# A change to a kernel

A Trainium2 kernel in raw Bass. Each change is traced through the code before it is run; then its result is given, and at the end why.

## The inputs

From the reference program:

~~~python
D_MODEL = 1024
BATCH = 1
SEQ = 256
DEPTH = 2
HEAD_DIM = 64
RET_HEADS = 4
FOX_HEADS = 4
RWKV_HEADS = 4
RET_W = RET_HEADS * HEAD_DIM
FOX_W = FOX_HEADS * HEAD_DIM
RWKV_W = RWKV_HEADS * HEAD_DIM
RET_CHUNK = 128
FOX_BLOCK = 128
ROPE_BASE = 10000.0
DECAY_LORA = 64
AAA_LORA = 64
GATE_LORA = 128
N_BRANCH = 3
D_FF = -(-(8 * D_MODEL) // (3 * 256)) * 256
NORM_EPS = 1e-6
RET_GN_EPS = 1e-5
RWKV_GN_EPS = 64e-5
RET_COLS = 4 * RET_W
FOX_COLS = 3 * FOX_W + FOX_HEADS
RWKV_COLS = 3 * RWKV_W + DECAY_LORA + AAA_LORA + GATE_LORA
GATE_COLS = N_BRANCH * D_MODEL
IN_COLS = RET_COLS + FOX_COLS + RWKV_COLS + GATE_COLS
GRID_W = 64
NQ_A = 4
NKV_A = 2
NQ_B = 4
NKV_B = 2
NH_C = 4
NQ_D = 4
NKV_D = 2
DIFF_DIM = HEAD_DIM // 2
BRANCH_W = 4 * HEAD_DIM
D_MIX = 4 * BRANCH_W
D_IN = (2 * NQ_A + 2 * NKV_A) * HEAD_DIM + (2 * NQ_B + 2 * NKV_B) * HEAD_DIM + 4 * NH_C * HEAD_DIM + (2 * NQ_D + 2 * NKV_D) * 2 * DIFF_DIM
Q_BLOCK = 128
WINDOW = 128
NA_KH = 8
NA_KW = 16
EPS = 1e-6
def setup_inputs(seed=0):
    out = dict(first_inputs(seed))
    for name, value in second_inputs(seed + 1).items():
        if name != "x":
            out[name + "_2"] = value
    return out
def setup_inputs(seed=0):
    import zlib
    import numpy as np
    out = dict(_drawn_inputs(seed))
    spreads = {}
    factors = {'ret_gn': 5.982,
     'fox_q_norm': 8.0,
     'fox_k_norm': 8.0,
     'rwkv_k_k': 8.0,
     'rwkv_k_a': 5.208,
     'rwkv_gn': 5.814,
     'norm_g_2': 6.055,
     'qn_a_2': 8.0,
     'kn_a_2': 8.0,
     'sink_b_2': 8.0,
     'rpb_c_2': 8.0,
     'lam_k1_2': 2.983,
     'lam_q2_2': 6.989,
     'lam_k2_2': 8.0,
     'subln_d_2': 8.0,
     'final_g_2': 2.783}
    for name, (base, spread) in spreads.items():
        noise = np.random.default_rng([zlib.crc32(name.encode()), seed]).standard_normal(out[name].shape)
        drawn = base * np.exp(spread * noise) if base else spread * noise
        out[name] = __import__('jax').numpy.asarray(drawn.astype(out[name].dtype))
    for name, factor in factors.items():
        out[name] = (out[name] * factor).astype(out[name].dtype)
    return out
~~~

## The kernel

This version passes the check below. Parts that the changes do not touch are left out, as marked.

~~~python
from contextlib import ExitStack
import numpy as np
import concourse.bass as bass
from concourse import mybir
F32 = mybir.dt.float32
F32R = mybir.dt.float32r
ALU = mybir.AluOpType
ACT = mybir.ActivationFunctionType
AX = mybir.AxisListType
P = 128
D = 1024
KT = D // P
S = 256
NT = S // P
DEPTH = 2
HD = 64
# ... lines 17 to 24 left out
RING = 6
# ... lines 26 to 104 left out
BRANCHES = [1, 0, 2]
# ... lines 106 to 109 left out
IN_STARTS = [RWKV0 + 256 * g for g in range(4)] + [256 * g for g in range(7)] + [GATE0 + 256 * m for m in GATE_ORDER]
TABLES = {n: v.shape[1] for n, v in constant_tables().items()}
# ... lines 112 to 118 stand in the diff
N_EARLY = sum(list(TABLES.values())[:N_EARLY])
def seen(t, causal):
    return (slice(0, P), slice(P, P + S))[t] if causal else slice(t * S, t * S + S)
def put(ap, at, n):
    dims = [list(d) for d in ap.ap]
    dims.insert(at, [0, n])
    return bass.AP(tensor=ap.tensor, offset=ap.offset, ap=dims)
class Signal:
    def __init__(self, ctx, nc, name, per, step=1, credit=0):
        self.sem = ctx.enter_context(nc.semaphore(name)) if isinstance(name, str) else name
        self.per, self.step, self.credit = per, step, credit
    def after(self, layer, k):
        return self.sem, layer * (self.per * self.step) + (k + self.credit) * self.step
# ... lines 132 to 134 left out
def build(nc, x_in, w_in, w_fox, lora_w, p_all, w_out, w_gate_up, w_down, cols, vec1, mu, w_in2, w_out2,
          vec2, rpb, tables, out):
    with ExitStack() as ctx:
        def sb(name, shape):
            return ctx.enter_context(nc.sbuf_tensor(name, shape, F32))
        def sig(name, per, step=1, credit=0):
            return Signal(ctx, nc, name, per, step, credit)
        bank = [ctx.enter_context(nc.psum_tensor(f"bank{b}", [P, 512], F32)) for b in range(8)]
# ... lines 143 to 148 left out
        ring = sb("ring", [P, RING, 2048])
# ... lines 150 to 156 left out
        table = sb("table", [P, N_TABLES])
        scratch_at = -(-nc.sbuf_base // 32) * 32
        scratch = sb("scratch", [P, 14336])
# ... lines 160 to 171 left out
        gate = arena[:, 0:6144].rearrange("p (m s) -> p m s", m=24)
# ... lines 173 to 183 left out
        root = sb("root", [P, S])
# ... lines 185 to 197 left out
        high2 = [(*in_high, in_third), (in_high[0], in_third, in_high[1])]
# ... lines 199 to 204 left out
        x_low = nc.alloc_sbuf_tensor_at("x_low", [P, KT, S], F32R, offset=x_at)
# ... lines 206 to 214 left out
        st = small[:, 16:512]
# ... lines 216 to 218 left out
        x_in_s = sig("x_first_half_in", 0, 16)
# ... lines 220 to 228 left out
        ring_in2 = [Signal(ctx, nc, ring_in[s].sem, U2[s], 16, credit=DEPTH * U1[s]) for s in range(RING)]
# ... lines 230 to 236 left out
        norms = Norm()
        in_hi = sig("in_high_done", 23)
        in_hi2 = goes_on(in_hi, G2)
# ... lines 240 to 244 left out
        first_in = sig("first_tables_in", 0, 16)
# ... lines 246 to 251 left out
        g_out = sig("g_out", 23)
# ... lines 253 to 346 left out
        gt_n = sig("gates_scaled", 6)
# ... lines 348 to 357 left out
        b_full = goes_on(g_full, G2)
        b_out = goes_on(g_out, G2)
# ... lines 360 to 370 left out
        b_mix = goes_on(rt_pc, 4)
# ... lines 372 to 377 left out
        rpb_in = sig("rpb_in", 1, 16)
# ... lines 379 to 385 stand in the diff
        r_t1, r_rot, r_t2 = (a.rearrange("p (t c) -> p t c", t=NT) for a in carve(10752, 1024, 1024, 1024))
# ... lines 387 to 390 left out
        fx, f_sp, f_c = (st[:, 400 + 8 * i:408 + 8 * i].rearrange("p (t h) -> p t h", t=NT) for i in range(3))
# ... lines 392 to 398 left out
        a_y = carve(13824, 512)[0]
        gT = a_y.rearrange("p (k s) -> p k s", k=2)
# ... lines 401 to 442 left out
        b_eg_t = carve(9728, 512)[0]
        b_t2 = carve(10240, 512)[0]
# ... lines 445 to 465 left out
        def _(sp):
            sp.dma_start(fresh[:, 0:4], x_in[:, 0:4]).then_inc(x_in_s.sem, 16)
            def load(signals, free, s, view, source):
                for f in free:
                    sp.wait_ge(*f)
                sp.dma_start(view, source).then_inc(signals[s].sem, 16)
# ... lines 472 to 475 left out
            for l in range(DEPTH):
                ll = slice(l, l + 1)
                for n in range(len(IN_STARTS)):
                    free = [g_full.after(l, n - 3)] if n >= 4 else [ffn_before(l, n)] if l else []
                    if l == 0 and n == 0:
# ... lines 481 to 484 left out
                        sp.dma_start(fresh[:, 4:8], x_in[:, 4:8]).then_inc(x_in_b.sem, 16)
# ... lines 486 to 492 left out
                    if n == 1:
                        sp.dma_start(w_f[:].rearrange("p k n -> p (k n)"), tile(w_fox[ll])).then_inc(wf_in.sem, 16)
                    if n == 4:
                        sp.dma_start(vec[:, 0:N_VEC1], vec1[ll].broadcast_to([P, N_VEC1])).then_inc(vec_in.sem, 16)
# ... lines 497 to 499 left out
                        sp.dma_start(w_mu, mu[ll].broadcast_to([P, 1024])).then_inc(mu_in.sem, 16)
# ... lines 501 to 503 left out
                for q, free in ((0, g_full.after(l, 22)), (1, g_full.after(l, 23)), (3, g_full.after(l, 23)), (2, mg.after(l, 4))):
                    s = SLOT1[26 + q]
                    load(ring_in, [free], s, ring[:, s, :], tile(w_out[ll, q]))
                def ffn_loads(it, half, free):
                    b = 3 * half
                    load(ring_in, [free[0]], b, ring[:, b, :], block_tile(w_gate_up, ll, it, 0))
                    load(ring_in, [free[1]], b + 1, ring[:, b + 1, :], block_tile(w_gate_up, ll, it, 1))
                    load(ring_in, [free[2]], b + 2, ring[:, b + 2, :], block_tile(w_down, ll, it, 0))
                def two_before(it):
                    return [w_lo[part].after(l, it - 1) for part in range(3)]
                ffn_loads(0, 0, [mg.after(l, 8), mg.after(l, 12), wo.after(l, KT)])
                ffn_loads(1, 1, [wo.after(l, KT), wo_half.after(l, 1), wo_half.after(l, 1)])
                with sp.Fori(0, FF_IT // 2 - 1) as j:
# ... lines 517 to 519 left out
            for l in range(DEPTH):
                ll = slice(l, l + 1)
                for n in range(G2):
                    if n < 4:
                        free = [ffn_before(DEPTH, n) if l == 0 else b_full.after(l - 1, G2) if n == 0 else wo2.after(l - 1, 1 + SLOT2[G2:].index(n))]
                    else:
                        free = [b_full.after(l, n - 3)]
                    load(ring_in2, free, SLOT2[n], ring[:, SLOT2[n], :], tile(w_in2[ll, n]))
                    if n == 4:
                        sp.wait_ge(*norms.summed.after(2 * DEPTH + l, 1))
                        sp.dma_start(vec[:, 0:N_VEC2], vec2[ll].broadcast_to([P, N_VEC2])).then_inc(vec2_in.sem, 16)
                    if n == 7:
                        sp.dma_start(bias_raw.rearrange("p t h r c -> p (t h r c)"), tile(rpb[ll])).then_inc(rpb_in.sem, 16)
# ... lines 533 to 542 stand in the diff
            def sum_squares(e):
                pe.wait_ge(*norms.folded.after(e, 1))
# ... lines 545 to 554 left out
            def spread_last():
                pe.wait_ge(*norms.root.after(FINAL, 1))
# ... lines 557 to 560 left out
            def split_operands(n, l=None):
                return (in_high[n % 2] if l is None else high2[l][n % 3]), in_low[n % 4]
            def token_major(w, out, t):
                for k in range(KT):
                    h = [v[:, k, t * P:(t + 1) * P] for v in (h_high, x_low)]
                    for i, (a, b) in enumerate(passes(h, [v[:, k, :] for v in w])):
                        last = mm(out, a, b, start=k == 0 and i == 0, stop=k == KT - 1 and i == 2)
                return last
            def half_pair(n, t, e, l=None, blocks=range(4)):
                w = [v[:].rearrange("p k n -> p (k n)").rearrange("p (k n) -> p k n", k=4) for v in split_operands(n, l)]
                for k in blocks:
                    c = n % 2 * 4 + k
                    if e is not None and n < 2 and t == 0 and k % 2 == 0:
                        pe.wait_ge(*norms.low.after(e, c // 2 + 1))
                    h = [v[:, c, t * P:(t + 1) * P] for v in (h_high, x_low)]
                    for i, (a, b) in enumerate(passes(h, [v[:, k, :] for v in w])):
# ... lines 577 to 583 left out
            def begin(n):
                w_high, w_low = (v[:].rearrange("p k n -> p (k n)").rearrange("p (k n) -> p k n", k=4) for v in split_operands(n))
                def part(h, w, k):
                    for t in range(NT):
                        last = mm(bank[t][:], h[:, 4 * n + k, t * P:(t + 1) * P], w[:, k, :],
                                  start=n == 0 and k == 0 and w is w_high and h is h_high, stop=n == 1 and k == 3 and w is w_low)
                    return last
                for half in range(2):
                    pe.wait_ge(*norms.high.after(0, 2 * n + half + 1))
# ... lines 593 to 599 stand in the diff
                for half in range(2):
                    pe.wait_ge(*(first_lo.after(0, n + 1) if half == 0 else in_lo.after(0, n + 1)))
                    for k in (2 * half, 2 * half + 1):
                        last = part(h_high, w_low, k)
                last.then_inc(g_full.sem, 1)
            def group(l, g):
                pe.wait_ge(*in_lo.after(l, g + 1))
                if g >= 4 and g % 2 == 0:
                    pe.wait_ge(*g_out.after(l, g - 2))
# ... lines 609 to 614 left out
            def fill(l, first, end):
                for n in range(first, end):
                    g, half, k2 = 11 + n // 4, n // 2 % 2, n % 2
                    if n % 4 == 0:
                        pe.wait_ge(*in_lo.after(l, g + 1))
                        pe.wait_ge(*g_out.after(l, 10 if g == 12 else g - 3))
                    for k in range(4 * k2, 4 * k2 + 4):
                        w = [v[:, k, half * P:(half + 1) * P] for v in split_operands(g)]
                        for i, (a, b) in enumerate(passes(w, (h_high[:, k, :], x_low[:, k, :]))):
# ... lines 624 to 935 left out
            def merge(l, i, blocks=range(4)):
# ... lines 937 to 941 left out
                for f2 in blocks:
                    n = 4 * i + f2
                    if n < 4:
                        pe.wait_ge(*g_out.after(l, 20 + n))
# ... lines 946 to 971 left out
            def ffn(l):
                e = 2 * l + 1
                def gate_up(it, half, first=False):
                    for part in range(2):
                        pe.wait_ge(*w_lo[part].after(l, it + 1))
                        w = [w_split[part][:, e, :].rearrange("p (k n) -> p k n", k=KT) for e in range(2)]
                        for f in range(2):
                            for k in range(KT):
                                if first and part == 0 and f == 0 and k % 2 == 0:
                                    pe.wait_ge(*norms.low.after(e, k // 2 + 1))
# ... lines 982 to 1018 left out
            for l in range(DEPTH):
                if l == 0:
                    begin(0)
                    begin(1)
                    pe.wait_ge(first_in.sem, 16)
# ... lines 1024 to 1104 left out
            def piece(l, n, blocks=range(KT)):
                if n >= 2 * G2:
# ... lines 1107 to 1115 left out
                    def part(m, k, a, b, stop=False):
                        return mm(bank[m // 2][:, m % 2 * S:(m % 2 + 1) * S], w[a][:, k, m * P:(m + 1) * P], m_[b][:, k, :],
                                  start=False, stop=stop)
# ... lines 1119 to 1149 left out
                if t == 1 and blocks.stop >= 4:
                    last.then_inc(b_full.sem, 1)
            def turn(l, base, jobs, ready, nready):
                pe.wait_ge(*ready.after(l, nready))
                for n, pieces in enumerate(jobs):
                    for i, piece in enumerate(pieces):
                        last = tp(bank[4 + n][:, i * P:(i + 1) * P], piece, ident)
                    last.then_inc(b_tp.sem, 1)
            def rows(n, w=HD):
                return slice(n % (P // w) * w, n % (P // w) * w + w)
# ... lines 1160 to 1163 left out
            for l in range(DEPTH):
                for n in range(10):
                    piece(l, n)
# ... lines 1167 to 1170 left out
                piece(l, 10)
                def attend(n, items, v, free, after):
                    scores, weigh, values = attention(l, att, 4 * n, 4 * n, items, 1, v, free)
# ... lines 1174 to 1181 stand in the diff
                    scores(2, 3)
                    weigh(1)
                    piece(l, p + 2)
                    values(0)
                    if n == 1:
                        piece(l, p + 3, range(2))
                    weigh(2)
                    piece(l, p + 3, range(2, 4) if n == 1 else range(KT))
# ... lines 1190 to 1192 left out
                    piece(l, p + 4)
# ... lines 1194 to 1201 left out
                piece(l, 26)
                scores(2, 3)
                weigh(0)
                piece(l, 27)
# ... lines 1206 to 1232 left out
            for t in range(NT):
                last = mm(bank[6][:, 4 * t:4 * t + 4], root[:, t * P:(t + 1) * P], tab["ones"][:, 0:4], start=True, stop=True)
# ... lines 1235 to 1237 left out
        def _(act):
            f = nc.scalar.activation
            def norm(e, source, save=None):
                for j in range(4):
# ... lines 1242 to 1244 left out
                    for k in (2 * j, 2 * j + 1):
                        last = f(h_high[:, k, :], source[:, k, :], ACT.Copy, scale=gain[:, e, k:k + 1])
# ... lines 1247 to 1250 left out
            def sums(e):
                act.wait_ge(*norms.summed.after(e, 1))
                f(sumsq, bank[4][:, 0:8].rearrange("p (t c) -> p t c", t=NT)[:, :, 0], ACT.Copy).then_inc(norms.sums.sem, 1)
            def scaled(to, source, scale):
                for t in range(NT):
                    last = f(to[:, t], source[:, t], ACT.Copy, scale=scale[:, t:t + 1])
                return last
# ... lines 1258 to 1263 stand in the diff
            def fetch_x(l, saved, back):
                act.wait_ge(*saved.after(l, 1))
                act.dma_start(x[:], x_kept).then_inc(back.sem, 16)
            def out_high(l, q, half=None):
                s = SLOT1[26 + q]
                act.wait_ge(*ring_in[s].after(l, SLOT1[:26 + q].count(s) + 1))
                c = slice(0, 2) if half is None else slice(half, half + 1)
                f(wo_high[q][:, c, :], ring[:, s, :].rearrange("p (k n) -> p k n", k=2)[:, c, :], ACT.Copy).then_inc(wo_hi.sem, 1)
            def merged_high(l, f2):
                act.wait_ge(*mg_out.after(l, 9 + f2))
                f(mT_high[:, 2 * f2:2 * f2 + 2, :], mT[:, 2 * f2:2 * f2 + 2, :], ACT.Copy).then_inc(mt_hi.sem, 1)
            def group(l, g, split=True):
# ... lines 1276 to 1280 left out
                if g == 1:
                    act.wait_ge(*norms.root.after(2 * l, 1))
                b = bank[g % 4][:].rearrange("p (t c) -> p t c", t=2)
                if g < PAIRED1:
                    if g % 2:
                        to = rw[:, :, (g - 1) * 256:(g + 1) * 256] if g < 4 else rf[:, :, (g - 5) * 256:(g - 3) * 256]
                        for t in range(NT):
                            last = f(to[:, t], bank[(g - 1 + t) % 4][:], ACT.Copy, scale=rstd_x[:, t:t + 1])
# ... lines 1289 to 1291 left out
                        last.then_inc(g_out.sem, 2)
                elif g < 11:
                    scaled(rf[:, :, (g - 4) * 256:(g - 3) * 256], b, rstd_x).then_inc(g_out.sem, 1)
                else:
                    m = 2 * GATE_ORDER[g - 11]
                    f(gate[:, m:m + 2, :], b, ACT.Copy).then_inc(g_out.sem, 1)
# ... lines 1298 to 1301 left out
            def gate_tanh(l, i):
                act.wait_ge(*gt_n.after(l, 2 * i + 2))
                g_ = gate[:, 16 - 8 * i:24 - 8 * i, :]
                f(g_, g_, ACT.Tanh, scale=0.5).then_inc(gt.sem, 1)
            def y_copy(l, b, tp_s, to, from_bank, done, scale=1.0):
                act.wait_ge(*tp_s.after(l, b + 1))
                f(to, from_bank[:].rearrange("p (c s) -> p c s", c=2), ACT.Copy, scale=scale).then_inc(done.sem, 1)
            def attention(l, a, i0, b0, comps, source, causal=False, sink=False):
                def exps(n):
# ... lines 1311 to 1321 left out
                    if sink:
                        last = f(st[:, 204 + 2 * n:206 + 2 * n], nmax[:, (i0 + n) * 2:(i0 + n) * 2 + 2], ACT.Exp, bias=v2("sink")[:, n:n + 1])
                    last.then_inc(a.ex.sem, 1)
                def copy(h):
                    act.wait_ge(*a.tp.after(l, b0 + h + 1))
                    w = seen(1, causal).stop
# ... lines 1328 to 1334 stand in the diff
            def first_high(j):
                act.wait_ge((x_in_s, x_in_b)[j // 2].sem, 16)
                for k in (2 * j, 2 * j + 1):
                    last = f(h_high[:, k, :], fresh[:, k, :], ACT.Copy, scale=gain[:, 0, k:k + 1])
# ... lines 1339 to 1341 left out
            first = ring[:, 0, :].rearrange("p (k n) -> p k n", k=KT)
            act.wait_ge(*ring_in[0].after(0, 1))
            f(in_high[0][:, 4:8, :], first[:, 4:8, :], ACT.Copy).then_inc(in_hi.sem, 1)
            first_high(2)
            first_high(3)
            second = ring[:, 1, :].rearrange("p (k n) -> p k n", k=KT)
            act.wait_ge(second_half_in.sem, 16)
            f(in_high[1][:, 0:4, :], second[:, 0:4, :], ACT.Copy).then_inc(second_hi.sem, 1)
            act.wait_ge(*ring_in[1].after(0, 1))
            f(in_high[1][:, 4:8, :], second[:, 4:8, :], ACT.Copy).then_inc(in_hi.sem, 1)
# ... lines 1352 to 1354 left out
            for l in range(DEPTH):
# ... lines 1356 to 1358 left out
                f(f_parts, bank[6][:, 0:S], ACT.Copy).then_inc(f_parted.sem, 1)
# ... lines 1360 to 1378 left out
                f(w_g, bank[4][:], ACT.Copy).then_inc(rl_g.sem, 1)
# ... lines 1380 to 1386 left out
                f(w_f3[:, 0:16], bank[6][:, 0:16], ACT.Copy).then_inc(rw_fc.sem, 1)
# ... lines 1388 to 1408 left out
                exps, copy = attention(l, fox, 0, 0, 1, lambda n: a_s[:, n % 2, :], causal=True)
# ... lines 1410 to 1420 left out
                f(yT[:, 1], bank[7][:].rearrange("p (c s) -> p c s", c=2), ACT.Copy, scale=0.5).then_inc(y_T.sem, 1)
                y_copy(l, 0, y_tp, yT[:, 0], bank[6], y_T, 0.25)
                for t in range(NT):
                    for i, to in enumerate((m_art, m_bk)):
                        act.wait_ge(*rt_tp.after(l, 2 * t + i + 1))
                        f(to[t], bank[4 + 2 * t + i][:].rearrange("p (a b s) -> p a b s", a=2, b=2), ACT.Copy).then_inc(rt_T.sem, 1)
# ... lines 1427 to 1477 left out
                def high(part, it, half, use, used=None, pair=None):
                    act.wait_ge(*ring_in[3 * half + part].after(l, use + (FFN_BASE[3 * half + part] + 1)))
                    if used is not None:
                        act.wait_ge(*used)
                    f(w_split[part if pair is None else pair][:, 0, :], ring[:, 3 * half + part, :], ACT.Copy).then_inc(w_hi[part].sem, 1)
# ... lines 1483 to 1511 left out
            def pair_out(l, g):
                act.wait_ge(*b_full.after(l, g + 2))
# ... lines 1514 to 1516 left out
            def next_high(l, g):
                act.wait_ge(*b_full.after(l, g + 1))
                in_split2(l, g + 3)
# ... lines 1520 to 1528 left out
            for l in range(DEPTH):
# ... lines 1530 to 1534 left out
                act.wait_ge(*norms.root.after(2 * DEPTH + l, 1))
                pair_out(l, 0)
                act.wait_ge(*b_ss.after(l, 1))
                f(st[:, 112:124], st[:, 100:112], ACT.Sqrt, scale=1.0 / HD, bias=eps6).then_inc(b_rs.sem, 1)
                next_high(l, 2)
                act.wait_ge(*b_lam.after(l, 1))
                f(st[:, 200:202], st[:, 200:202], ACT.Exp).then_inc(b_lame.sem, 1)
# ... lines 1542 to 1547 left out
                def out_high(q):
                    s = SLOT2[G2 + q]
                    act.wait_ge(*ring_in2[s].after(l, SLOT2[:G2 + q].count(s) + 1))
                    f(o2_high[q][:], ring[:, s, :].rearrange("p (k n) -> p k n", k=2), ACT.Copy).then_inc(o2_hi.sem, 1)
                def mixed_high(n):
                    act.wait_ge(*b_mT.after(l, n + 1))
                    f(mix_high[n][:], mixT[n], ACT.Copy).then_inc(mx_hi.sem, 1)
# ... lines 1555 to 1558 left out
                exps, copy = attention(l, att, 0, 0, 1, lambda n: bank[4 + n % 2])
# ... lines 1560 to 1563 left out
                next_high(l, 5)
                copy(0)
                copy(1)
                exps(2)
                exps(3)
                copy(2)
                next_high(l, 6)
                copy(3)
# ... lines 1572 to 1575 left out
                exps, copy = attention(l, att, 4, 4, 1, lambda n: a_s[:, n % 2, :], sink=True)
# ... lines 1577 to 1579 left out
                copy(0)
                copy(1)
                mixed_high(0)
                next_high(l, 7)
# ... lines 1584 to 1591 stand in the diff
                act.wait_ge(*b_out.after(l, 10))
                gate_sigmoid(l, 2304)
                act.wait_ge(*bias_ok.after(l, 2))
                out_high(0)
                exps, copy = attention(l, att, 8, 8, 1, lambda n: a_s[:, n % 2, :])
# ... lines 1597 to 1600 left out
                copy(0)
                copy(1)
# ... lines 1603 to 1605 left out
                copy(2)
                copy(3)
                turned(l, 6, 256, 32 ** -0.5)
                out_high(1)
                act.wait_ge(*b_full.after(l, G2))
                scaled(z2[:, :, (G2 - 1) * 256:G2 * 256], bank[(G2 - 1) % 4][:].rearrange("p (t c) -> p t c", t=2), rstd_x)\
                    .then_inc(b_out.sem, 1)
                fetch_x(l, x_saved2, x_back2)
                mixed_high(2)
# ... lines 1615 to 1633 stand in the diff
                f(b_t2, bank[7][:], ACT.Square).then_inc(b_lame.sem, 1)
                act.wait_ge(*b_dss.after(l, 1))
                f(st[:, 236:244], st[:, 228:236], ACT.Sqrt, scale=1.0 / HD, bias=eps6).then_inc(b_drs.sem, 1)
                if l + 1 < DEPTH:
                    in_split2(l + 1, 0)
                y_copy(l, 3, b_mtp, mix_high[3][:], bank[7], mx_hi, 0.5)
                if l + 1 < DEPTH:
                    act.wait_ge(*wo2.after(l, 3))
                    in_split2(l + 1, 1)
                if l + 1 < DEPTH:
                    norm(2 * DEPTH + l + 1, fresh, x_saved2)
                else:
# ... lines 1646 to 1649 left out
                    f(root[:], bank[4][:, 0:S], ACT.Copy).then_inc(last_parted.sem, 1)
                    act.wait_ge(*norms.summed.after(FINAL, 1))
                    f(sumsq, bank[6][:, 0:8].rearrange("p (t c) -> p t c", t=NT)[:, :, 0], ACT.Sqrt, scale=1.0 / (32 * D), bias=eps6)\
                        .then_inc(norms.sums.sem, 1)
# ... lines 1654 to 1660 stand in the diff
            tt, ts, cp, red = nc.vector.tensor_tensor, nc.vector.tensor_scalar, nc.vector.tensor_copy, nc.vector.tensor_reduce
            stt, rec = nc.vector.scalar_tensor_tensor, nc.vector.reciprocal
            fence = dve.drain
            def norm(e, add, source, low):
                def low_part(j):
                    dve.wait_ge(*norms.high.after(e, j + 1))
                    for k in (2 * j, 2 * j + 1):
                        last = stt(low[:, k, :], source[:, k, :], gain[:, e, k:k + 1], h_high[:, k, :].bitcast(F32),
                                   ALU.mult, ALU.subtract)
                    last.then_inc(norms.low.sem, 1)
                for j in range(4):
                    add(j)
                    if j and low is not None:
                        low_part(j - 1)
                if low is not None:
# ... lines 1676 to 1683 left out
            def diagonal(e):
                dve.wait_ge(*norms.root.after(e, 1))
# ... lines 1686 to 1688 left out
            def spread(e):
                dve.wait_ge(*norms.spread.after(SPREADS.index(e), 1))
                cp(root[:], bank[5][:, 0:S]).then_inc(norms.spread_out.sem, 1)
                fence()
            def in_split2(l, n):
                dve.wait_ge(*in_hi2.after(l, n + 1))
                tt(in_low[n % 4][:], ring[:, n % 4, :].rearrange("p (k n) -> p k n", k=KT), high2[l][n % 3][:].bitcast(F32),
                   ALU.subtract).then_inc(in_lo2.sem, 1)
            def half_split2(l, n, half):
                dve.wait_ge(*in_hi2.after(l, n + 1))
# ... lines 1699 to 1710 left out
            def in_split(l, n, high, low):
                dve.wait_ge(*high.after(l, n + 1))
                tt(in_low[n % 4][:], ring[:, n % 4, :].rearrange("p (k n) -> p k n", k=KT), in_high[n % 2][:].bitcast(F32),
                   ALU.subtract).then_inc(low.sem, 1)
# ... lines 1715 to 1815 left out
            def first_low_part(j):
# ... lines 1817 to 1819 left out
                last.then_inc(norms.low.sem, 1)
# ... lines 1821 to 1834 left out
            for l in range(DEPTH):
                fold(2 * l)
                dve.wait_ge(*wf_in.after(l, 1))
                tt(w_f32[:, :, 0:NH], w_f[:], put(gain[:, 2 * l, :], 2, NH), ALU.mult).then_inc(f_gain.sem, 1)
                in_split(l, 2, in_hi, in_lo)
                if l == 0:
                    dve.wait_ge(first_in.sem, 16)
# ... lines 1842 to 1844 left out
                def projected_low(i):
                    dve.wait_ge(*g_out.after(l, 2 * i + 2))
# ... lines 1847 to 1890 left out
                dve.wait_ge(*g_out.after(l, 6))
# ... lines 1892 to 1897 left out
                for i, (to, n) in enumerate(((w_lw, "w0"), (w_a, "a0"))):
                    dve.wait_ge(*rl_mm.after(l, i + 1))
                    tt(rows4(to), rows4(bank[6 + i][:]), put(v1(n), 1, NT), ALU.add).then_inc(rl_z.sem, 1)
# ... lines 1901 to 1934 left out
                dve.wait_ge(*g_out.after(l, 10))
                fq = rf[:, :, FOX0:FOX0 + 2 * W4]
                head_sums(heads(rows4(f_n)), heads(fq), st[:, 0:16].rearrange("p (t h) -> p t h", t=NT)).then_inc(fox_ss.sem, 1)
# ... lines 1938 to 1952 left out
                y8, c8 = bank[4][:].rearrange("p (g c) -> p g c", c=HD), r_c.rearrange("p (g c) -> p g c", c=HD)
# ... lines 1954 to 1959 left out
                head_sums(r_y.rearrange("p (g c) -> p g c", c=HD), c8, st[:, 32:40]).then_inc(ret_var.sem, 1)
# ... lines 1961 to 1970 left out
                attention(l, fox, 0, 4, 1, lambda n: tab["causal"], causal=True, between={3: lambda: half_split(l, 14, 0)},
                          splits={3: lambda l: half_split(l, 14, 1)})
# ... lines 1973 to 1978 left out
                def merged(n):
# ... lines 1980 to 1985 left out
                    g_, acc = (gate[:, 8 * c + 2 * f2:8 * c + 2 * f2 + 2, :] for c in (b, BRANCHES[0]))
                    if i == 0:
                        stt(g_, g_, 1.0, src, ALU.add, ALU.mult).then_inc(mg_out.sem, 1)
# ... lines 1989 to 2061 left out
                def variance(t):
                    head_sums(w_c2.rearrange("p (h c) -> p h c", h=NH), heads_of(t), st[:, 88 + 8 * t:92 + 8 * t]).then_inc(rt_ysq.sem, 1)
                def third_gates():
                    dve.wait_ge(*g_out.after(l, 23))
                    for half in range(2):
                        g_ = gate[:, 4 * half:4 * half + 4, :]
                        tt(g_, g_, put(root[:], 1, 4), ALU.mult).then_inc(gt_n.sem, 1)
# ... lines 2069 to 2112 left out
                def low(part, it, half, pair=None):
                    dve.wait_ge(*w_hi[part].after(l, it + 1))
                    w = w_split[part if pair is None else pair]
                    tt(w[:, 1, :], ring[:, 3 * half + part, :], w[:, 0, :].bitcast(F32), ALU.subtract)\
                        .then_inc(w_lo[part].sem, 1)
# ... lines 2118 to 2177 left out
                norm(2 * l + 2, fed, fresh, x_low)
            for l in range(DEPTH):
                for n in range(1 if l else 2, 3):
                    in_split2(l, n)
                fold(2 * DEPTH + l)
                for n in range(3, 5):
                    in_split2(l, n)
                def qk6(c0):
                    return z2[:, :, c0:c0 + 384].rearrange("p t (h c) -> p t h c", c=HD)
                def silu_gate(l, n, c0):
                    dve.wait_ge(*b_eg.after(l, n))
                    return stt(rows4(b_eg_t), rows4(b_eg_t), 1.0, z2[:, :, c0:c0 + W4], ALU.add, ALU.mult)
                def gate_ready(l, n, c0):
                    silu_gate(l, n, c0).then_inc(b_mix.sem, 1)
# ... lines 2192 to 2198 left out
                def out_low(q, k):
                    dve.wait_ge(*o2_hi.after(l, q + 1))
                    tt(o2_low[q][:, k], ring[:, SLOT2[G2 + q], k * D:(k + 1) * D], o2_high[q][:, k].bitcast(F32), ALU.subtract)\
                        .then_inc(o2_lo.sem, 1)
# ... lines 2203 to 2211 stand in the diff
                head_sums(q_t1, qk6(0), a12).then_inc(b_ss.sem, 1)
                dve.wait_ge(*vec2_in.after(l, 1))
                q0, k0 = VEC2["lam_q1"][0], VEC2["lam_k1"][0]
                tt(st[:, 260:324], vec[:, q0:q0 + 64], vec[:, k0:k0 + 64], ALU.mult)
                fence()
                red(st[:, 200:202], st[:, 260:324].rearrange("p (a c) -> p a c", a=2), AX.X, ALU.add).then_inc(b_lam.sem, 1)
                ts(st[:, 330:394], v2("subln"), v2("one_less"), None, ALU.mult)
                dve.wait_ge(*b_rs.after(l, 1))
                rec(st[:, 112:124], st[:, 112:124])
                fence()
                tt(q_rot, qk6(0), put(st[:, 112:124].rearrange("p (t h) -> p t h", t=NT), 3, HD), ALU.mult)
                fence()
                for h0, h1, n in ((0, 4, "qn_a"), (4, 6, "kn_a")):
                    tt(q_rot[:, :, h0:h1, :], q_rot[:, :, h0:h1, :], put(put(v2(n), 1, h1 - h0), 1, NT), ALU.mult)
                fence()
                rope(q_rot, q_t1, q_t2, q_rot, 6, "axial", 16).then_inc(b_rot.sem, 1)
                for n in range(5, 7):
                    in_split2(l, n)
                gate_ready(l, 1, 512)
                attention(l, att, 0, 4, 1, None, splits={1: lambda l: in_split2(l, 7)})
                dve.wait_ge(*b_out.after(l, 6))
                rope(q_rot, q_t1, q_t2, qk6(768), 6, "full", 32).then_inc(b_rot.sem, 1)
                in_split2(l, 8)
                dve.wait_ge(*b_lame.after(l, 1))
                tt(nlam, st[:, 201:202], st[:, 200:201], ALU.subtract)
                fence()
# ... lines 2238 to 2246 stand in the diff
                gate_ready(l, 3, 2304)
                dve.wait_ge(*bias_ok.after(l, 2))
                attention(l, att, 8, 4, 1, lambda n: bias[:, :, n, :],
                          splits={1: lambda l: (in_split2(l, 12), mixed_low(1))})
                dve.wait_ge(*b_out.after(l, 12))
                rope(q_rot, q_t1, q_t2, qk6(2560), 6, "half", 16).then_inc(b_rot.sem, 1)
# ... lines 2253 to 2259 left out
                attention(l, att, 12, 8, 2, None, splits={1: lambda l: mixed_low(2), 5: lambda l: out_low(2, 1), 7: lambda l: out_low(3, 1)},
                          mixing={5: lambda l: out_low(2, 0), 7: lambda l: out_low(3, 0)})
                silu_gate(l, 4, 3072)
                fence()
# ... lines 2264 to 2277 stand in the diff
                    .then_inc(mx_lo.sem, 1)
                next_half(0, 1)
                dve.wait_ge(*x_back2.after(l, 1))
                def mixed2(j):
                    dve.wait_ge(*wo2_end.after(l, j + 1))
                    k = slice(2 * j, 2 * j + 2)
                    tt(fresh[:, k, :], x[:, k, :], bank[j][:].rearrange("p (f s) -> p f s", f=2), ALU.add)\
                        .then_inc(x_ready.sem, 1)
                if l + 1 < DEPTH:
                    norm(2 * DEPTH + l + 1, mixed2, fresh, x_low)
# ... lines 2288 to 2290 left out
                for k in (2 * j, 2 * j + 1):
                    ts(x_gained[:, k, :], fresh[:, k, :], gain[:, FINAL, k:k + 1], None, ALU.mult)
# ... lines 2293 to 2299 stand in the diff
            def inverse_root(out_, sums, scale, bias, done):
                n = sums.shape[1]
# ... lines 2302 to 2304 left out
                    pool.drain()
                nc.gpsimd.tensor_tensor(out_, sums, minus_half.broadcast_to([P, n]), ALU.pow).then_inc(done.sem, 1)
# ... lines 2307 to 2312 stand in the diff
            norm(0)
            pool.dma_start(table[:, N_SHIFT:N_EARLY], tables[:, N_SHIFT:N_EARLY]).then_inc(consts_in.sem, 16)
            pool.wait_ge(zeroed.sem, 3)
            for l in range(DEPTH):
                pool.wait_ge(*rk_ss.after(l, 1))
                inverse_root(st[:, 56:64], st[:, 48:56], None, None, rk_rs)
                if l == 0:
                    pool.dma_start(table[:, N_EARLY:], tables[:, N_EARLY:]).then_inc(late_in.sem, 16)
                pool.wait_ge(*fox_ss.after(l, 1))
                inverse_root(st[:, 16:32], st[:, 0:16], 1.0 / HD, 1e-6, fox_rstd)
                pool.wait_ge(*ret_var.after(l, 1))
                inverse_root(st[:, 40:48], st[:, 32:40], 1.0 / HD, 1e-5, ret_rstd)
                def out_low(q, half, hi):
                    pool.wait_ge(*wo_hi.after(l, hi))
                    for c in (slice(0, D // 2), slice(D // 2, D)):
# ... lines 2328 to 2337 stand in the diff
                gate_scale(0)
# ... lines 2339 to 2347 left out
            for l in range(DEPTH):
                pool.wait_ge(late_in.sem, 16)
                pool.wait_ge(*rpb_in.after(l, 1))
                pool.wait_ge(*b_mix.after(l, 2))
                for t in range(NT):
                    nc.gpsimd.tensor_tensor(bias[:, t].rearrange("p h (r c) -> p h r c", r=4), bias_raw[:, t],
                                            put(near[:, t], 1, NH), ALU.add).then_inc(bias_ok.sem, 1)
# ... lines 2355 to 2361 stand in the diff
    from concourse.bass_utils import run_bass_kernel_spmd
# ... lines 2363 to 2366 left out
    for i, n in enumerate(("rwkv_w2", "rwkv_a2", "rwkv_g2")):
# ... lines 2368 to 2421 left out
~~~

## The check

Each version is built for the chip and then run in the instruction-level simulator with its race detector on. The run must end, and the outputs must be finite and agree with the reference within bounds. A version can fail by a data race, a semaphore race, a deadlock, NaN or inf, wrong values, a read of memory that it has not written, or a refusal by the build. The simulator fills memory that was never written with NaN and refuses most reads of bytes that still belong to an earlier tile. The race detector takes semaphore waits and drains, with what follows from them, as order. Queue order serves between TensorE's matmuls and transposes, except in the row-tile case below; on another engine it does not order a compute instruction's write after an earlier compute instruction's read, whatever the distance. It also counts as data races, when nothing orders them, two engines on one PSUM bank and 32-partition quadrant, reads included; two matmuls from different row tiles of one tiling mode into one bank and quadrant; and two Pool instructions in which different Q7 cores both read or both write the same 16 partitions, the cores being counted from each operand's start partition. A wait on an engine's compute instruction covers its earlier compute instructions. Most reads of SBUF or PSUM bytes last written under another tensor's name are refused, padding included.

## Change 1, to the kernel above

~~~diff
--- before.py
+++ after.py
@@ -112,7 +112,7 @@
 N_TABLES = sum(TABLES.values())
 SPREADS = [*range(2 * DEPTH)]
 PAIRED1, PAIRED2 = 10, 12
-OUT_PIECES = ((0, 3), (3, 6), (6, 8))
+OUT_PIECES = ((0, 2), (2, 4), (4, 6), (6, 8))
 N_FIRST = TABLES["ident"] + TABLES["eps"] + TABLES["ones"] + TABLES["part"]
 N_SHIFT = N_FIRST + TABLES["dshift"] + TABLES["carry"]
 N_EARLY = list(TABLES).index("decay")
@@ -379,7 +379,7 @@
         bias_ok = sig("bias_ok", 2)
         wo2 = sig("wo2_full", 3)
         wo2_end = goes_on(ff_end, 4)
-        fin = sig("fin", 2)
+        fin = sig("fin", 3)
         last_part, last_parted, last_root, fin_pool, spread_two = (goes_on(s, 1) for s in (f_part, f_parted, f_gain, fox_sp, fox_aug))
         passed = sig("passed", 0)
         out_done = sig("out_done", 0, 16)
@@ -533,10 +533,10 @@
                 for q, n in enumerate((10, 11, 12, 12)):
                     s = SLOT2[G2 + q]
                     load(ring_in2, [b_full.after(l, n)], s, ring[:, s, :], tile(w_out2[ll, q]))
-            for i, (k0, k1) in enumerate(OUT_PIECES[:2]):
+            for i, (k0, k1) in enumerate(OUT_PIECES[:3]):
                 sp.wait_ge(*fin.after(0, i + 1))
                 sp.dma_start(out[:, k0:k1], squares[:, k0:k1]).then_inc(out_done.sem, 16)
-            sp.wait_ge(out_done.sem, 48)
+            sp.wait_ge(out_done.sem, 64)
         @block.tensor
         def _(pe):
             mm, tp = nc.tensor.matmul, nc.tensor.transpose
@@ -593,7 +593,11 @@
                     pe.wait_ge(*((first_hi, second_hi)[n].after(0, 1) if half == 0 else in_hi.after(0, n + 1)))
                     for k in (2 * half, 2 * half + 1):
                         part(h_high, w_high, k)
-                for half in range(2):
+                    if n == 0:
+                        pe.wait_ge(*norms.low.after(0, half + 1))
+                        for k in (2 * half, 2 * half + 1):
+                            part(x_low, w_high, k)
+                for half in range(2 if n else 0):
                     pe.wait_ge(*norms.low.after(0, 2 * n + half + 1))
                     for k in (2 * half, 2 * half + 1):
                         part(x_low, w_high, k)
@@ -1174,8 +1178,11 @@
                     p = 11 + 5 * n
                     pe.wait_ge(*b_qk.after(l, 2 * n + 2))
                     scores(0, 1)
-                    piece(l, p)
+                    if n == 2:
+                        piece(l, p)
                     y_transposes(l, n, b_eg_t, b_mix, n + 1, b_mtp, bank[6])
+                    if n < 2:
+                        piece(l, p)
                     piece(l, p + 1)
                     pe.wait_ge(*b_gT.after(l, n + 1))
                     weigh(0)
@@ -1258,6 +1265,12 @@
             def in_split2(l, n):
                 act.wait_ge(*ring_in2[n % 4].after(l, n // 4 + 1))
                 f(high2[l][n % 3][:], ring[:, n % 4, :].rearrange("p (k n) -> p k n", k=KT), ACT.Copy).then_inc(in_hi2.sem, 1)
+            def half_high2(l, n, half):
+                act.wait_ge(*ring_in2[n % 4].after(l, n // 4 + 1))
+                c = slice(4 * half, 4 * half + 4)
+                last = f(high2[l][n % 3][:, c, :], ring[:, n % 4, :].rearrange("p (k n) -> p k n", k=KT)[:, c, :], ACT.Copy)
+                if half:
+                    last.then_inc(in_hi2.sem, 1)
             def in_split(l, n, slots, done):
                 act.wait_ge(*slots[n % 4].after(l, n // 4 + 1))
                 f(in_high[n % 2][:], ring[:, n % 4, :].rearrange("p (k n) -> p k n", k=KT), ACT.Copy).then_inc(done.sem, 1)
@@ -1328,7 +1341,6 @@
                     f(a_pt[:, h % 2, 0:w], bank[6][:, 0:w], ACT.Copy).then_inc(a.pt.sem, 1)
                 return exps, copy
             act.dma_start(gain[:], cols).then_inc(gains_in.sem, 16)
-            act.dma_start(table[:, 0:N_FIRST], tables[:, 0:N_FIRST]).then_inc(first_in.sem, 16)
             act.wait_ge(zeroed.sem, 1)
             f(small[:, 10:11], zeros[:, 0:1].bitcast(F32), ACT.Copy)
             act.wait_ge(gains_in.sem, 16)
@@ -1584,8 +1596,10 @@
                 exps(2)
                 exps(3)
                 copy(2)
-                next_high(l, 8)
+                act.wait_ge(*b_full.after(l, 9))
+                half_high2(l, 11, 0)
                 copy(3)
+                half_high2(l, 11, 1)
                 turned(l, 4, 512, qs)
                 pair_out(l, 8)
                 next_high(l, 9)
@@ -1615,19 +1629,19 @@
                 exps, copy = attention(l, att, 12, 12, 2, lambda n: bank[4 + n % 2])
                 exps(0)
                 exps(1)
+                copy(0)
                 exps(2)
                 exps(3)
-                copy(0)
                 out_high(2)
+                copy(1)
                 exps(4)
                 exps(5)
-                copy(1)
                 gate_sigmoid(l, 3072)
                 act.wait_ge(*wo2.after(l, 1))
                 out_high(3)
+                copy(2)
                 exps(6)
                 exps(7)
-                copy(2)
                 f(small[:, 9:10], eps6, ACT.Sqrt)
                 copy(3)
                 act.wait_ge(*att.y.after(l, 4))
@@ -1654,7 +1668,7 @@
                     act.wait_ge(*spread_two.after(0, 1))
                     f(root[:], bank[7][:, 0:S], ACT.Copy).then_inc(last_root.sem, 1)
                     act.wait_ge(*fin_pool.after(0, 1))
-                    k0, k1 = OUT_PIECES[2]
+                    k0, k1 = OUT_PIECES[3]
                     act.dma_start(out[:, k0:k1], squares[:, k0:k1]).then_inc(out_done.sem, 16)
         @block.vector
         def _(dve):
@@ -2203,9 +2217,6 @@
                 def out_lows(q):
                     for k in range(2):
                         out_low(q, k)
-                def gated():
-                    fence()
-                    tt(a_y, a_y, b_eg_t, ALU.mult).then_inc(b_mix.sem, 1)
                 dve.wait_ge(*b_out.after(l, 2))
                 dve.wait_ge(*x_saved2.after(l, 1))
                 a12 = st[:, 100:112].rearrange("p (t h) -> p t h", t=NT)
@@ -2238,9 +2249,10 @@
                 tt(nlam, nlam, v2("lam_init"), ALU.subtract)
                 gated_turned(0)
                 gate_ready(l, 2, 1280)
+                in_split2(l, 9)
                 window = tab["window"].rearrange("p (t s) -> p t s", t=NT)
                 attention(l, att, 4, 4, 1, lambda n: window, sink=True,
-                          splits={1: lambda l: in_split2(l, 9), 3: lambda l: in_split2(l, 10)})
+                          splits={3: lambda l: in_split2(l, 10)})
                 in_split2(l, 11)
                 gated_turned(1)
                 mixed_low(0)
@@ -2264,14 +2276,15 @@
                 g8 = b_eg_t.rearrange("p (g c) -> p g c", c=HD)
                 tt(g8, g8, put(st[:, 330:394], 1, 8), ALU.mult)
                 dve.wait_ge(*att.y.after(l, 4))
-                y8, t8, o8 = (v.rearrange("p (g c) -> p g c", c=HD) for v in (a_y, b_t2, bank[7][:]))
+                y8, t8 = (v.rearrange("p (g c) -> p g c", c=HD) for v in (a_y, b_t2))
                 dve.wait_ge(*b_lame.after(l, 2))
                 red(st[:, 228:236], t8, AX.X, ALU.add).then_inc(b_dss.sem, 1)
+                fence()
+                tt(a_y, bank[7][:], b_eg_t, ALU.mult)
                 dve.wait_ge(*b_drs.after(l, 1))
                 rec(st[:, 236:244], st[:, 236:244])
                 fence()
-                tt(y8, o8, put(st[:, 236:244], 2, HD), ALU.mult)
-                gated()
+                tt(y8, y8, put(st[:, 236:244], 2, HD), ALU.mult).then_inc(b_mix.sem, 1)
                 next_half(0, 0)
                 dve.wait_ge(*mx_hi.after(l, 4))
                 stt(mix_low[3][:], bank[7][:].rearrange("p (k s) -> p k s", k=2), 0.5, mix_high[3][:].bitcast(F32), ALU.mult, ALU.subtract)\
@@ -2293,7 +2306,7 @@
             dve.wait_ge(*norms.sums.after(FINAL, 1))
             rec(rstd_x, sumsq).then_inc(norms.root.sem, 1)
             dve.wait_ge(*norms.spread.after(len(SPREADS), 1))
-            for k0, k1 in OUT_PIECES[:2]:
+            for k0, k1 in OUT_PIECES[:3]:
                 tt(squares[:, k0:k1, :], x_gained[:, k0:k1, :], put(bank[5][:, 0:S], 1, k1 - k0), ALU.mult).then_inc(fin.sem, 1)
         @block.gpsimd
         def _(pool):
@@ -2307,6 +2320,8 @@
             def norm(e):
                 pool.wait_ge(*norms.sums.after(e, 1))
                 inverse_root(rstd_x, sumsq, 1.0 / D, 1e-6, norms.root)
+            pool.wait_ge(x_in_s.sem, 16)
+            pool.dma_start(table[:, 0:N_FIRST], tables[:, 0:N_FIRST]).then_inc(first_in.sem, 16)
             pool.wait_ge(ring_in[1].sem, 16)
             pool.dma_start(table[:, N_FIRST:N_SHIFT], tables[:, N_FIRST:N_SHIFT]).then_inc(shift_in.sem, 16)
             pool.wait_ge(first_in.sem, 16)
@@ -2328,10 +2343,12 @@
                         nc.gpsimd.tensor_tensor(wo_low[q][:, half, c], ring[:, SLOT1[26 + q], half * D + c.start:half * D + c.stop],
                                                 wo_high[q][:, half, c].bitcast(F32), ALU.subtract).then_inc(wo_lo_p.sem, 1)
                 def gate_scale(i):
-                    pool.wait_ge(*g_out.after(l, 15 + 4 * i))
-                    for half in range(2):
-                        g_ = gate[:, 16 - 8 * i + 4 * half:20 - 8 * i + 4 * half, :]
-                        nc.gpsimd.tensor_tensor(g_, g_, put(root[:], 1, 4), ALU.mult).then_inc(gt_n.sem, 1)
+                    for q in range(4):
+                        pool.wait_ge(*g_out.after(l, 12 + 4 * i + q))
+                        g_ = gate[:, 16 - 8 * i + 2 * q:18 - 8 * i + 2 * q, :]
+                        last = nc.gpsimd.tensor_tensor(g_, g_, put(root[:], 1, 2), ALU.mult)
+                        if q % 2:
+                            last.then_inc(gt_n.sem, 1)
                 def variance_root(t):
                     pool.wait_ge(*rt_ysq.after(l, t + 1))
                     inverse_root(st[:, 72 + 8 * t:76 + 8 * t], st[:, 88 + 8 * t:92 + 8 * t], 1.0 / HD, 64e-5, rt_yrs)
@@ -2355,7 +2372,7 @@
                 if l + 1 < DEPTH:
                     norm(2 * DEPTH + l + 1)
             pool.wait_ge(*last_root.after(0, 1))
-            k0, k1 = OUT_PIECES[2]
+            k0, k1 = OUT_PIECES[3]
             nc.gpsimd.tensor_tensor(squares[:, k0:k1, :], x_gained[:, k0:k1, :], put(root[:], 1, k1 - k0), ALU.mult).then_inc(fin_pool.sem, 1)
 def kernel(**inputs):
     import concourse.bacc as bacc
~~~

### Trace

1. Hunks in order.
   - `OUT_PIECES` goes from three pieces to four, `fin` per from 2 to 3, and the SP loop covers three pieces, with the final wait at 64.
   - PE `begin`: the x_low × w_high pass for n=0 moves into the first half loop (banks 0 and 1, `norms.low`).
   - PE `attend`: `y_transposes` precedes `piece(l, p)` for n<2 (bank 6, `b_mix`).
   - ACT `half_high2`, used for group 11, replaces `next_high(l, 8)` (`high2`, `in_hi2`).
   - The first-table DMA moves from the ACT queue to the Pool queue (`first_in`).
   - ACT's last attention: the copies move ahead of later `exps`.
   - DVE: `gated` is removed, `in_split2(l, 9)` moves ahead of attention 1, and the last gating is reassociated (`a_y`, bank 7, `b_mix`).
   - Pool `gate_scale` works in quarters (`g_out`, `gt_n`).

2. Output tail. DVE makes pieces (0,2), (2,4), (4,6) and reaches fin 3. SP waits 1, 2, 3 and issues three DMAs. Pool makes (6,8) and ACT stores it after `fin_pool`. The increments are 4 × 16 = 64, equal to the new wait. Every column 0..7 is covered once, and both `OUT_PIECES[2]` uses became `[3]`. Counts agree.

3. `begin(0)`. The start flag needs `n == 0 and k == 0 and w is w_high and h is h_high`, so the first matmul into each of banks 0 and 1 still carries start. Half 0 does k=0,1 high×high, then waits `norms.low.after(0, 1)` and does k=0,1 low×high. Half 1 waits high 2, `in_hi` 1 and low 2. The trailing loop is `range(2 if n else 0)`, so n=0 does not repeat the pass, while n=1 keeps waits 3 and 4. Stop is still the last high×low matmul of n=1. Could the earlier low wait close a cycle? Low part j depends on ACT's `first_high(j)`, and `begin` waited on these low parts before it signalled anything in the earlier code too. No printed signal leaves PE between the two positions, so none closes a cycle.

4. First tables. ACT loses the DMA; Pool waits `x_in_s` ≥ 16, an unconditional SP load at the head of its queue, then issues the same range with the same 16. Pool's own `first_in` wait stands after the issue. PE (`pe.wait_ge(first_in.sem, 16)`) and DVE wait on the same semaphore. It is a plain uncast copy, which the Trainium skill allows from GpSimd. The printed ACT lines next to the removed DMA read `zeros` and `gain`, not the table.

5. `attend`, n=0, p=11. Piece 11 is the second half of group 5 and gives b_full 6. Now `y_transposes` waits `b_mix` 1 before it. Can `b_mix` 1 depend on b_full 6? DVE reaches `gate_ready(l, 1, 512)` after `in_split2` 5 and 6, which need `in_hi2` 6 and 7, from `next_high` 2 and 3, thus b_full 3 and 4. The gate's columns 512..767 are from groups 2 and 3, from `pair_out(l, 2)`, b_full 4. ACT must run that gate before its first `exps`, since DVE's attention follows `gate_ready`. `next_high(l, 5)`, needing b_full 6, is printed after the attention set-up. The place of `pair_out(l, 4)`, which also needs b_full 6, is left out; no printed line puts it ahead of the gate.

6. `attend`, n=1, p=16. Pieces up to 15 are issued, so b_full 8 is reachable. `b_mix` 2 needs columns 1280..1535, groups 4 and 5, b_full 6. DVE's predecessors are `in_split2(8)`, which needs `in_hi2` 9 from `next_high` 5, and the gated turn of attention 0. Neither needs piece 16. The added `in_split2(l, 9)` comes after `gate_ready(l, 2)` and needs `in_hi2` 10 from `next_high(l, 6)`, b_full 7; that call is printed before ACT's second attention. Its buffer `in_low[1]` held group 5, finished by b_full 7. The loop is open.
   Bank 6: `scores` and the preceding `b_qk` wait stand before both positions. The moved pieces 11 and 16 write banks 1 and 0, and the reordered matmuls share one queue. The body of `y_transposes` is left out.

7. `half_high2(l, 11, h)`. It waits b_full 9, as `next_high(l, 8)` did through g+1, then `ring_in2[3]` with count 11//4+1 = 3. It writes `high2[l][2]` columns 0..3 and later 4..7; group 8, the previous holder, is finished at b_full 9. Only half 1 increments, so `in_hi2` still rises once, to 12. DVE's `in_split2(l, 11)` waits 12, which covers the earlier ACT half. ACT's `copy(3)` now sits between the halves; it waits on PE's `weigh(3)`, and DVE takes group 11 only after its attention loop, so no cycle is visible.

8. Last attention on ACT. Two components make a head, so `copy(0)` needs exps 0 and 1, `copy(1)` 2 and 3, `copy(2)` 4 and 5. The new order places each copy after its own pair. PE prints `scores(2, 3)` before `weigh(0)`; those scores reuse banks 4 and 5 freed by exps 0 and 1, not by exps 2. `copy(1)` likewise follows exps 3. `out_high(3)` keeps its wait on `wo2` 1 and stays after `copy(1)`. Could DVE's head mix want a later exp? Its internal loop is left out; the printed hooks fall at 1, 5 and 7, the ends of heads, consistent with mixing by pair.

9. Last gating. DVE waits `att.y` 4 and `b_lame` 2, the latter raised by ACT's Square of bank 7, so ACT's read is finished before DVE reads bank 7. The added fence closes the `g8` write to `b_eg_t` before the tensor_tensor, and any earlier DVE read of `a_y`. Only one operand is PSUM. `rec` and its fence then order the `a_y` write before the in-place product. (o·g)·r equals (o·r)·g up to rounding. `b_mix`: `gate_ready` three times plus this one is 4 per layer, matching `goes_on(rt_pc, 4)`, so hidden `gated_turned` cannot have relied on an increment from the removed `gated`. PE writes transposes to bank 7 only after that fourth increment.

10. `gate_scale`. For i=0 the waits are 12, 13, 14, 15 and the slices 16:18, 18:20, 20:22, 22:24; for i=1, 16..19 and 8..15. Group 11 brings `g_out` to 12. This needs `GATE_ORDER` to begin 8, 9, 10, 11, 4, 5, 6, 7; that line is left out, but the old wait at 15 for all of 16:24 requires the set 8..11 first. `gt_n` rises at q=1 and q=3: two per call, plus two from `third_gates`, per 6. Is `root` ready at `g_out` 12? Group 11 needs `in_lo` 12 from DVE, and `spread` ends with a fence; where DVE calls it is left out.

11. No fault follows from the printed lines. The riskiest new access is Pool's quarter read of `gate` at `g_out` 12+4i+q, closed by the ACT `then_inc(g_out.sem, 1)` on each group if the order is ascending. Next is the earlier `b_mix` wait before piece 11, closed by the gate's dependence on groups 2 and 3. The forecast is a pass, with a deadlock or race in unseen lines as the residual risk.

Verdict before the run: it passes the check (chance of passing: 77 in 100).

### Result

The version passed the check. It also gave the right result on a Trainium2 chip.

## Why change 1 passed

A near version failed with a data race:

~~~text
RaceCondition: Single-core race (core 0)
READ(scratch) without proper synchronization with prior op WRITE(scratch) which is DVE instruction #899, but this READ is only synchronized with DVE instructions through #898.
Prior Instruction I-10268 : DVE TensorTensor out=[dt.float32@scratch_set+9728:[[14336, 128], [1, 512]]] in=[dt.float32@scratch_set+9728:[[14336, 128], [1, 512]], dt.float32@small_set+346:[[512, 128], [0, 8], [1, 64]]] op=AluOpType.mult 
Current Instruction I-10272 : DVE TensorTensor out=[dt.float32@scratch_set+13824:[[14336, 128], [1, 512]]] in=[dt.float32@bank7_set:[[512, 128], [1, 512]], dt.float32@scratch_set+9728:[[14336, 128], [1, 512]]] op=AluOpType.mult 
~~~

From that version to this one:

~~~diff
--- before.py
+++ after.py
@@ -2280,4 +2280,5 @@
                 dve.wait_ge(*b_lame.after(l, 2))
                 red(st[:, 228:236], t8, AX.X, ALU.add).then_inc(b_dss.sem, 1)
+                fence()
                 tt(a_y, bank[7][:], b_eg_t, ALU.mult)
                 dve.wait_ge(*b_drs.after(l, 1))
~~~

The pass depends most clearly on the new `fence()` before `tt(a_y, bank[7][:], b_eg_t, ALU.mult)`. Removing `gated` took away the fence that stood in it. The multiply by `b_eg_t` also moved earlier, to directly after the `red`.

In the near version, I-10268 writes `scratch_set+9728`, which is `carve(9728, 512)`, or `b_eg_t`. Its second input, `small_set+346`, is `st[:, 330:394]`, because `st` starts at column 16, so the writer is `tt(g8, g8, ...)`. I-10272 reads bank 7 and `b_eg_t` and writes offset 13824, `a_y`. Both are DVE instructions. The message gives order only through DVE #898, while the write is #899: neither the printed `fence()` before the `g8` lines nor the waits on `att.y` and `b_lame` covered it.

The rule comes from the check and the message: DVE queue order does not make a write visible to a later read, while a drain does. `fence = dve.drain`, so the added line supplies that order. The old code also multiplied by the gate only after a fence.

The vector page of the Trainium skill measures such stale reads, but says one intervening DVE operation removes them. The `red` stands between, so harm on a chip is unclear for the near version (not run there). The passing version was right on a chip.

The trace in hindsight. The forecast was right. Step 9 decided it: "The added fence closes the `g8` write to `b_eg_t`" names the pair that the near version's message reports. The recounts hold: 64 for `out_done`, 4 for `b_mix`, 6 for `gt_n`, 12 for `in_hi2`. Step 11 put Pool's `gate` read and the `b_mix` wait first; the near version broke at step 9's place instead. Left-out lines carry the place of `pair_out(l, 4)` in step 5, the banks of `piece` in step 6, the mixing by pair in step 8, and `GATE_ORDER` and the call of `spread` in step 10. The pass settles these doubts for the simulator: no deadlock, race or wrong value came of them.

To carry over. When a helper holding a fence is removed or its product is moved earlier, find each same-engine DVE write that the moved operation reads, and check that a drain or a wait covering that write still stands between them.
